# A change to a kernel

A Trainium2 kernel in raw Bass. Each change is traced through the code before it is run; then its result is given, and at the end why.

## The inputs

From the reference program:

~~~python
D_MODEL = 1024
BATCH = 1
SEQ = 512
DEPTH = 2
CHUNK = 64
N_MIXERS = 2
FOX_HEADS = 8
FOX_HEAD_DIM = D_MODEL // FOX_HEADS
Q_BLOCK = 128
RET_HEADS = 4
RET_QK_DIM = D_MODEL // RET_HEADS
RET_V_DIM = 2 * D_MODEL // RET_HEADS
D_FF = -(-8 * D_MODEL // (3 * 256)) * 256
ROPE_BASE = 10000.0
EPS = 1e-6
N_FOX_LAYERS = (DEPTH + 1) // 2
N_RET_LAYERS = DEPTH // 2
N_NSA_LAYERS = (DEPTH + N_MIXERS - 1) // N_MIXERS
N_DIFF_LAYERS = DEPTH // N_MIXERS
REL_BUCKETS = 32
REL_MAX_DIST = 128
N_BIAS_MAPS = 16
NSA_HEADS = 16
NSA_GROUPS = 4
NSA_HPG = NSA_HEADS // NSA_GROUPS
NSA_HEAD_DIM = D_MODEL // NSA_HEADS
NSA_WIDTH = NSA_HEADS * NSA_HEAD_DIM
NSA_KV = NSA_GROUPS * NSA_HEAD_DIM
CMP_BLOCK = 32
CMP_STRIDE = 16
CMP_HIDDEN = 2 * NSA_HEAD_DIM
SEL_BLOCK = 64
SEL_TOPK = 8
WINDOW = 512
NSA_QBLOCK = 64
NSA_SPLIT_SIZES = [NSA_WIDTH] + [NSA_KV] * 6 + [3 * NSA_HEADS, NSA_WIDTH]
NSA_IN = sum(NSA_SPLIT_SIZES)
DIFF_HEADS = 8
DIFF_HALF = D_MODEL // (2 * DIFF_HEADS)
def setup_inputs(seed=0):
    out = dict(first_inputs(seed))
    for name, value in second_inputs(seed + 1).items():
        if name != "x":
            out[name + "_2"] = value
    return out
def setup_inputs(seed=0):
    import zlib
    import numpy as np
    out = dict(_drawn_inputs(seed))
    spreads = {}
    factors = {}
    for name, (base, spread) in spreads.items():
        noise = np.random.default_rng([zlib.crc32(name.encode()), seed]).standard_normal(out[name].shape)
        drawn = base * np.exp(spread * noise) if base else spread * noise
        out[name] = __import__('jax').numpy.asarray(drawn.astype(out[name].dtype))
    for name, factor in factors.items():
        out[name] = (out[name] * factor).astype(out[name].dtype)
    return out
~~~

## The kernel

This version passes the check below. Parts that the changes do not touch are left out, as marked.

~~~python
import math
from contextlib import ExitStack
import numpy as np
import concourse.bass as bass
from concourse import mybir
F32 = mybir.dt.float32
F32R = mybir.dt.float32r
ACT = mybir.ActivationFunctionType
ALU = mybir.AluOpType
AX = mybir.AxisListType
S = 512
D = 1024
# ... lines 13 to 18 left out
RAW_SLOTS, HL_SLOTS = 4, 5
# ... lines 20 to 52 left out
FFG = [(0, 256)] + [(256 + g * 512, 512) for g in range(5)]
SEVENS = (1, 2, 3, 4)
STEPS = (("X", "A11"), ("Y", "S2"), ("W", "S1"), ("X", "A12"), ("Y", "S3"), ("W", "S4"), ("Z", "A22"))
# ... lines 56 to 58 left out
QUADS = ("B11", "B12", "B22", "B21")
# ... lines 60 to 62 left out
UNIT = ("B11", "T1", "T2", "B21", "T3", "B22", "T4")
UNIT_AFTER = {0: (("T1", 0),), 1: (("T1", 1),), 3: (("T2", 0), ("T2", 1)), 4: (("T3", 0),), 5: (("T3", 1),), 6: (("T4", 0),), 7: (("T4", 1),)}
UNIT_STEPS = (("X", "A11"), ("Z", "S1"), ("Y", "S2"), ("X", "A12"), ("Y", "S3"), ("W", "S4"), ("Z", "A22"))
UNIT_BANKS = {"X": (0, 1), "Z": (2, 3), "Y": (4, 5), "W": (6, 7)}
PAIRED_BANKS = (0, 1, 4, 5), (2, 3, 6, 7)
UNIT_PARTS = {"C11": (0, 0), "C12": (0, 1), "C21": (1, 0), "C22": (1, 1)}
def weight_chunks():
    loads, chunks, turn = [], [], [0]
    def slot():
        turn[0] += 1
        return (turn[0] - 1) % RAW_SLOTS
# ... lines 74 to 85 stand in the diff
            for c in range(2):
                chunks.append((2, 512, where[c], form, (n, c)))
    def seven(name, r0, rows, halves):
        first, n = len(loads), len(chunks)
        where = {q: first + k for k, q in enumerate(QUADS)}
# ... lines 91 to 93 left out
        for form in SEVEN:
# ... lines 95 to 99 left out
    def ffn(i):
        def gate_up(g):
            c0, n = FFG[g]
            block8(f"ffi{i}", (c0, n))
            block8(f"ffi{i}", (FF + c0, n))
        def down(g):
            c0, n = FFG[g]
# ... lines 107 to 120 left out
        block8("fox", (b * 512, 512))
# ... lines 122 to 131 stand in the diff
                plain("reto", r0, 2, ((half * 512, 512),))
# ... lines 133 to 145 left out
    block8("diffo", (0, 512))
# ... lines 147 to 152 stand in the diff
DIFF_STEPS = 33
TAIL_PARTS = range(16 * len(DIFF_FILL) - 3, 16 * len(DIFF_FILL))
POST_BANKS = [6, 7, 4, 5]
CMP_BANK = 2
# ... lines 157 to 165 left out
        self.bank = {}
# ... lines 167 to 171 left out
    def up(self, name, *keys, step=1):
        v = self.count.get(name, 0) + step
        self.count[name] = v
        for key in keys:
            self.value[name, key] = v
        self.newest[name.split("_")[0]] = (name, v)
        return self.sem(name), step
    def at(self, name, key):
        if self.counting:
            return self.sem(name), 0
        return self.sem(name), self.value[name, key]
# ... lines 183 to 194 left out
        self.do, self.met = engine, {}
        self.use = self.split = self.held = self.flip = 0
        self.free = {b: [] for b in range(8)}
        self.formed = None
        self.unit = [None, None]
        self.x = [None] * 4
    def wait_ge(self, sem, value):
        if value and self.met.get(id(sem), 0) < value:
            self.met[id(sem)] = value
            self.do.wait_ge(sem, value)
# ... lines 205 to 207 left out
def stage_begins(lane, T, before):
    for engine in ("pe", "act", "dve", "pool"):
        lane.wait_ge(*T.end(engine, before))
class Memory:
    pass
def memory(nc, ctx, I, C, out, scratch, kept):
    M = Memory()
    M.I, M.C, M.scratch = I, C, scratch
    M.kept = kept.rearrange("(t p) n -> p t n", p=128)
    M.x_rows = I["x"][0].rearrange("(t p) n -> p t n", p=128)
    M.out_rows = out[0].rearrange("(t p) n -> p t n", p=128)
    M.W = {
        "fox": I["fox_w_in"][0], "foxo": I["fox_w_out"][0], "ret": I["ret_w_in"][0], "reto": I["ret_w_out"][0],
        "ffi0": I["ffn_w_in"][0], "ffi1": I["ffn_w_in"][1], "ffo0": I["ffn_w_out"][0], "ffo1": I["ffn_w_out"][1],
        "nsa": I["nsa_w_in_2"][0], "nsao": I["nsa_w_out_2"][0], "diff": I["diff_w_in_2"][0], "diffo": I["diff_w_out_2"][0],
    }
    n = [0]
    def sb(stack, name, shape, dt=F32):
        n[0] += 1
        return stack.enter_context(nc.sbuf_tensor(f"{name}_{n[0]}", shape, dt))
    M.bank = [ctx.enter_context(nc.psum_tensor(f"bank{i}", [128, 512], F32)) for i in range(8)]
# ... lines 229 to 233 left out
    M.X = sb(ctx, "x", [128, 4, D])
    M.HTh, M.HTl = sb(ctx, "hTh", [128, 8, S], F32R), sb(ctx, "hTl", [128, 8, S], F32R)
    M.ident = sb(ctx, "ident", [128, 128])
    M.xn = [sb(ctx, "xn", [128, D]) for _ in range(2)]
    M.raw = [sb(ctx, "raw", [128, 1024])[:, :] for _ in range(RAW_SLOTS)]
    M.hl = [(sb(ctx, "wh", [128, 1024], F32R), sb(ctx, "wl", [128, 1024], F32R)) for _ in range(HL_SLOTS)]
    M.smalls = sb(ctx, "smalls", [128, CELLS, 4])
    M.spare = [M.xn[k // 2][:, k % 2 * S:k % 2 * S + S] for k in range(4)]
    def norm_rows(stack, junk=512):
        return sb(stack, "gain", [128, D]), sb(stack, "junk", [128, junk]), sb(stack, "cells", [128, 4, 8])
    M.norm = {}
    with ExitStack() as stack:
        M.norm["n0"] = norm_rows(stack)
        M.factors, M.minus_half, M.nought = sb(stack, "factors", [1, D]), sb(stack, "minus", [1, 128]), sb(stack, "nought", [128, S])
    with ExitStack() as stack:
        f = M.fox = Memory()
        f.qT, f.kT, f.V = sb(stack, "qT", [128, 8, S]), sb(stack, "kT", [128, 8, S]), sb(stack, "V", [128, 4, D])
# ... lines 251 to 263 left out
        f.kept, f.form = [sb(stack, "kept", [128, 2, S]) for _ in range(2)], sb(stack, "form", [128, 1024])
        return f
    with ExitStack() as stack:
        M.ffn = [ffn()]
# ... lines 268 to 271 left out
    with ExitStack() as stack:
        r = M.ret = Memory()
        r.V = sb(stack, "Vr", [128, 4, 2048])
        with ExitStack() as sub:
            r.tmp = [sb(sub, "tmp", [128, 2, S]) for _ in range(2)]
        r.s = forms | {"S4": (sb(stack, "rsh", [128, 4, 256], F32R), sb(stack, "rsl", [128, 4, 256], F32R))}
        r.bst, r.mv, r.cell = sb(stack, "bst", [128, 16, 6]), sb(stack, "mv", [128, 16, 2]), sb(stack, "vcell", [128, 5, 16])
        with ExitStack() as sub:
            r.qk = [sb(sub, "qr", [128, 8, S]), sb(sub, "kr", [128, 8, S])]
            pT0 = sb(sub, "pTr", [128, 4, S])
# ... lines 282 to 293 stand in the diff
        M.form = M.ffn[1].form
        M.gained = [x[:, k:k + 2, :].rearrange("p k c -> p (k c)") for x in (M.ffn[1].sg, M.ffn[1].pr) for k in (0, 2)]
# ... lines 296 to 321 left out
            M.Y = [sb(stack, "Y", [128, 4, D])]
# ... lines 323 to 325 left out
        d.qT, d.kT, d.V, d.Z = (sb(stack, "qd", [128, 8, S]), sb(stack, "kd", [128, 8, S]), sb(stack, "vd", [128, 4, D]),
                                sb(stack, "zd", [128, 8, S]))
# ... lines 328 to 337 left out
        M.Y.append(sb(stack, "Y", [128, 4, D]))
# ... lines 339 to 345 left out
def form_buffer(M, where, name):
# ... lines 347 to 353 stand in the diff
    nk, width, where, form, _ = CHUNKS[n]
    if form is None:
        return M.raw[LOADS[where][5]][:, 0:nk * width]
    if is_unit(n):
        return unit_buffer(M, n, SUMS[form][0] if form in SUMS else form)
    return form_buffer(M, where, SUMS[form][0] if form in SUMS else form)[:, 0:nk * width]
def chunk_loaded(T, n):
    _, _, where, form, first = CHUNKS[n]
    if form in SUMS:
# ... lines 363 to 389 left out
def load_chunk(lane, T, M, n):
    name, r0, nk, cols, _, slot = LOADS[n]
# ... lines 392 to 394 left out
    for c0, k in cols:
        src = M.W[name][r0:r0 + nk * 128, c0:c0 + k].rearrange("(t p) n -> p t n", p=128)
        lane.do.dma_start(view[:, :, a:a + k], src).then_inc(*T.up(f"raw{slot}", n, step=16))
        a += k
def sp_program(sp, T, M):
    at, up = T.at, T.up
    def load_x(t):
# ... lines 402 to 409 stand in the diff
            sp.wait_ge(*at("dve_lo", last))
            if CHUNKS[last][3] is not None:
                sp.wait_ge(*at("dve_form", (CHUNKS[last][4], "T3")))
        load_chunk(sp, T, M, n)
    sp.do.dma_start(M.X[:, 0, 0:512], M.x_rows[:, 0, 0:512]).then_inc(*up("xleft", "x", step=16))
    sp.do.dma_start(M.X[:, 0, 512:1024], M.x_rows[:, 0, 512:1024]).then_inc(*up("x0", "x", step=16))
    sp.do.dma_start(M.factors[:, :], M.I["norm_mix"][0:1, :]).then_inc(*up("ldn0", "row", step=16))
# ... lines 417 to 440 left out
    for half in range(2):
# ... lines 442 to 461 left out
    at, up, I = T.at, T.up, M.I
# ... lines 463 to 496 left out
    at, up, f = T.at, T.up, M.fox
# ... lines 498 to 512 left out
    at, up, b = T.at, T.up, M.bias
# ... lines 514 to 522 left out
def pool_ret(pool, T, M):
    at, up, r = T.at, T.up, M.ret
# ... lines 525 to 531 left out
    for half in range(2):
        for w in range(2):
            for f in (0, 2):
                n, tb = half * 4 + f, r.tmp[c % 2]
                pool.wait_ge(*at("dve_rope", (w, n + 1, "sin")))
                pool.do.tensor_tensor(r.qk[w][:, n, :], r.qk[w][:, n, :], tb[:, 1, :], ALU.subtract).then_inc(*up("pool_rope", (w, n)))
                pool.wait_ge(*at("dve_rope", (w, n + 1, "cos")))
                pool.do.tensor_tensor(r.qk[w][:, n + 1, :], r.qk[w][:, n + 1, :], tb[:, 0, :], ALU.add).then_inc(
                    *up("pool_rope", (w, n + 1), ("pair", c)))
                c += 1
        if half == 0:
# ... lines 543 to 549 stand in the diff
def quarter(x, k, s):
    return x[:, 4 * k:4 * k + 4, 256 * s:256 * s + 256]
def pool_forms(pool, T, M):
    at, up = T.at, T.up
    def step(form, n, a, b, op):
        pool.do.tensor_tensor(M.ret.sum[form], a, b, op).then_inc(*up("pool_s", (form, n)))
        pool.wait_ge(*at("pool_s", (form, n)))
    def h(k, s):
        return quarter(M.HTh, k, s).bitcast(F32)
    def l(k, s):
        return quarter(M.HTl, k, s).bitcast(F32)
    for k in range(0, 8, 4):
        for name, key in turned("n2")(k, None):
            pool.wait_ge(*at(name, key))
    s1, s2, s3, s4 = (M.ret.sum[f] for f in ("S1", "S2", "S3", "S4"))
    step("S1", 0, h(0, 1), h(1, 1), ALU.add)
    step("S1", 1, s1, l(0, 1), ALU.add)
    step("S1", 2, s1, l(1, 1), ALU.add)
# ... lines 568 to 581 stand in the diff
    k, s = {"A11": (0, 0), "A12": (1, 0), "A22": (1, 1), "S3": (0, 1)}[form]
    return quarter(M.HTh, k, s), quarter(M.HTl, k, s)
def pool_nsa(pool, T, M):
    at, up, a, I = T.at, T.up, M.nsa, M.I
# ... lines 586 to 591 left out
    pool.do.dma_start(M.kept, M.X[:, :, :]).then_inc(*up("stx", "kept", step=16))
    def load_bt(h):
        src = bass.AP(tensor=M.scratch.tensor, offset=M.scratch.offset + h * 1024 + 384, ap=[[1, 128], [1, 512]])
# ... lines 595 to 598 left out
    def load_w1(n):
        src = I[f"nsa_cmp_w1_{n}_2"][0].rearrange("(t p) n -> p t n", p=128)
# ... lines 601 to 658 left out
def pool_diff(pool, T, M):
    at, up, d, I = T.at, T.up, M.diff, M.I
# ... lines 661 to 665 left out
    def load_bt(h):
        for m in range(2):
            k = 2 * h + m
            src = bass.AP(tensor=M.scratch.tensor, offset=M.scratch.offset + k * 1024 + 384, ap=[[1, 128], [1, 512]])
# ... lines 670 to 689 left out
    for part, cells in enumerate(OCELLS):
# ... lines 691 to 698 left out
    for name, key in pe.free[b]:
# ... lines 700 to 703 left out
def pe_product(pe, T, M, tag, mode, rows, operand, ready, width, freed, late=None, ahead_of_last=None, banks=None):
# ... lines 705 to 745 left out
    T.bank[tag] = [b]
# ... lines 747 to 750 left out
        for name, key in ready(k, None):
# ... lines 752 to 756 left out
    pe.free[b] = freed(0)
def pe_by_tile(pe, T, M, tags, operand, ready, freed, late=None, closes=None, mode="T", turn_at=3):
# ... lines 759 to 799 left out
    for j, (where, form) in enumerate(STEPS):
# ... lines 801 to 820 left out
def pe_unit(pe, T, M, u, turn):
    at = T.at
    for j, (where, form) in enumerate(UNIT_STEPS):
        n = pe.use
        pe.use += 2
        h, l = ret_form(M, form)
        if form[0] == "S":
            pe.wait_ge(*at("act_rs", form))
            pe.wait_ge(*at("dve_rs", form))
# ... lines 830 to 840 stand in the diff
                pe_bank(pe, T, b)
            elif where in ("X", "Z"):
                pe.wait_ge(*at("act_seed", (u, "Y" if where == "X" else "Z", r)))
            else:
                pe.wait_ge(*at("act_seed", (u, "Y" if j == 2 else "W", r)))
            for c in range(2):
                wh, wl, nk = chunk_views(M, n + c)
                pe_weights(pe, T, n + c)
                for k in range(nk):
                    x, y = h[:, c * nk + k, cols], l[:, c * nk + k, cols]
                    for q, (a, w) in enumerate([(x, wh), (x, wl), (y, wh)]):
                        end = c == 1 and k == nk - 1 and q == 2
                        i = pe.do.matmul(M.bank[b][:, :], a, w[:, k, :], start=j < 2 and c == 0 and k == 0 and q == 0, stop=end,
                                         skip_group_check=True)
                if r == 1 or c == 1:
                    i.then_inc(*T.up("pe_product", *[("ret unit", u, j, r)] * c, *[("chunk", n + c)] * r))
def seven_form(f, g, form):
    a, b = f.ah[g % 2], f.al[g % 2]
    if form in f.s:
# ... lines 860 to 874 left out
    for half in range(2):
# ... lines 876 to 906 left out
    for half in range(2):
# ... lines 908 to 914 left out
        pe.free[bi] = [("act_ht", (norm, t, half)), ("dve_ht", (norm, t, half))]
def dve_frees(name, tag):
    return lambda o: [(name, (tag, o))]
def pe_busy(pe, T, M, times):
    pe.wait_ge(*T.at("dve_half", "nought"))
    for _ in range(times):
# ... lines 921 to 927 left out
        pe.free[b] = [("act_gain", c)]
# ... lines 929 to 941 left out
    at, up, f, h_ = T.at, T.up, M.fox, halves(M)
    ready = turned("n0")
# ... lines 944 to 963 left out
        pe.free[b] = [("dve_max", ("fox", n))]
# ... lines 965 to 971 left out
        pe.free[b] = [("act_pt", ("fox", n))]
# ... lines 973 to 1006 left out
def pe_ffn(pe, T, M, i, late, closes):
    at, up, f, ready, h_ = T.at, T.up, M.ffn[i], turned(late[0]), halves(M)
# ... lines 1009 to 1046 left out
def pe_ret(pe, T, M):
    at, up, r, h_ = T.at, T.up, M.ret, halves(M)
    ready = turned("n2")
    pe.flip ^= 1
    pe_by_tile(pe, T, M, ["ret v0"], h_, ready, lambda tag, o: [("act_out", (tag, o))], late=("n2", {2: (3,)}),
               turn_at=2)
    for half in range(2):
# ... lines 1054 to 1061 stand in the diff
            pe_bank(pe, T, j)
            for w in range(2):
# ... lines 1064 to 1068 left out
            i.then_inc(*up("pe_score", ("ret", h, j)))
            pe.free[j] = [("dve_decay", (h, j))]
    scores(0)
    for h in range(4):
        if h < 3:
            scores(h + 1)
# ... lines 1075 to 1081 stand in the diff
                                 start=j == 0, stop=j == i)
            t.then_inc(*up("pe_pv", ("ret", h, i)))
            pe.free[b] = [("act_y", (h, i))]
    T.note("pe", "ret attention")
    def turn(g):
        banks = T.bank["ret turn", g] = PAIRED_BANKS[g == 2]
        for t in range(4):
            b = banks[t]
            pe_bank(pe, T, b)
            pe.wait_ge(*at("dve_gated", (g, t)))
# ... lines 1092 to 1094 left out
            i.then_inc(*up("pe_turned", ("ret", g, t)))
            pe.free[b] = [("act_ht", ("ret", g, t)), ("dve_ht", ("ret", g, t))]
    def out_group(g):
# ... lines 1098 to 1103 left out
        if g == 3:
            pe_by_tile(pe, T, M, tags, operand, y_ready, lambda tag, o: [("dve_x", (tag, o))], closes=("n3", {1: (0,), 2: (1,), 3: (2,)}))
# ... lines 1106 to 1112 stand in the diff
    out_group(0)
# ... lines 1114 to 1120 left out
def pe_nsa(pe, T, M):
    at, up, a, h_ = T.at, T.up, M.nsa, halves(M)
    ready = turned("n4")
# ... lines 1124 to 1132 left out
    pe.free[b] = [("dve_pe", 1)]
# ... lines 1134 to 1146 left out
        pe.free[b] = [("act_hid", w)]
# ... lines 1148 to 1157 left out
    pe.free[b] = [("dve_gate", "copy")]
# ... lines 1159 to 1164 left out
    pe.free[b] = [("act_kcmp", "hi"), ("dve_kcmp", "lo")]
# ... lines 1166 to 1171 left out
    pe.free[b] = [("dve_vcmp", "values")]
    pe.flip = 1
# ... lines 1174 to 1185 left out
        pe.free[CMP_BANK] = [("dve_cmp", (2 * t + par, 3, "max")) for par in range(2)]
# ... lines 1187 to 1196 left out
        qs, pe.free[b] = slice(i * 128, i * 128 + 128), [("dve_max", ("nsa", n))]
# ... lines 1198 to 1213 left out
        pe.free[b] = [("dve_pt" if nsa_dve(n) else "act_pt", ("nsa", n))]
# ... lines 1215 to 1267 left out
    at, up, d, h_ = T.at, T.up, M.diff, halves(M)
    ready = turned("n5")
# ... lines 1270 to 1276 left out
    pe.free[b] = [("dve_sub", "subln")]
# ... lines 1278 to 1286 left out
        T.bank[tag] = [6, 7, 6, 7]
# ... lines 1288 to 1325 left out
        pe.free[b] = [("act_pt", ("diff", n))]
# ... lines 1327 to 1348 left out
        pe.free[b] = [("dve_pr", k)]
# ... lines 1350 to 1397 left out
    pe.flip = 0
# ... lines 1399 to 1402 left out
def act_split(act, T, M):
    n = act.split
    if n == len(CHUNKS):
        return
    act.split += 1
    src = chunk_source(M, n)
    act.wait_ge(*chunk_loaded(T, n))
    if n >= HL_SLOTS:
        act.wait_ge(*T.at("pe_product", ("chunk", n - HL_SLOTS)))
    nk, width = CHUNKS[n][0:2]
    if width in BESIDE:
        act.wait_ge(*T.at("pool_blank", "beside"))
        act.do.activation(chunk_views(M, n)[0], src.rearrange("p (t n) -> p t n", t=nk), ACT.Copy).then_inc(*T.up("act_hi", n))
        return
    act.do.activation(M.hl[n % HL_SLOTS][0][:, 0:src.shape[1]], src, ACT.Copy).then_inc(*T.up("act_hi", n))
# ... lines 1418 to 1421 left out
def act_product(act, T, M, chunks, n_out=0, take=None):
    for c in range(chunks):
        if c == chunks - 1:
            for o in range(n_out):
                take(o)
        act_split(act, T, M)
def act_by_tile(act, T, M, take=None, late=None):
# ... lines 1429 to 1441 left out
    _, junk, cells = M.norm[norm]
# ... lines 1443 to 1450 left out
    for half in range(2):
# ... lines 1452 to 1456 left out
        for half in range(2):
# ... lines 1458 to 1495 left out
    at, up, f = T.at, T.up, M.fox
    act_by_tile(act, T, M, late=("n0", {1: (2,), 2: (3,)}))
# ... lines 1498 to 1502 left out
        act.do.activation(u, u, ACT.Exp, scale=-1.0).then_inc(*up("act_f", "exp"))
        act.wait_ge(*at("act_f", "exp"))
        act.do.activation(u, u, ACT.Ln, bias=1.0).then_inc(*up("act_f", "ln"))
# ... lines 1506 to 1523 left out
        act.do.activation(buf, buf, ACT.Exp, bias=mx, scale=-1.0, accum_out=sm).then_inc(*up("act_exp", ("fox", n)))
# ... lines 1525 to 1556 left out
    at, up, f = T.at, T.up, M.ffn[i]
# ... lines 1558 to 1574 left out
    def high(g, form):
        act.wait_ge(*at("dve_sum", (i, g, form)))
        act.do.activation(seven_form(f, g, form)[0], seven_sum(f, form), ACT.Copy).then_inc(*up("act_s", (i, g, form)))
# ... lines 1578 to 1608 left out
        for _ in range(3):
# ... lines 1610 to 1656 left out
        for half in range(2):
# ... lines 1658 to 1673 left out
def act_ret(act, T, M):
    at, up, r = T.at, T.up, M.ret
    def take_v(h):
        def take(o):
            if h == 0:
                stage_begins(act, T, "ffn0")
            act.wait_ge(*at("pe_product", (f"ret v{h}", o)))
            act.do.activation(r.V[:, o, h * 512:h * 512 + 512], M.bank[T.bank[f"ret v{h}"][o]][:, :], ACT.Copy).then_inc(
                *up("act_out", (f"ret v{h}", o)))
        return take
# ... lines 1684 to 1690 stand in the diff
            act.wait_ge(*at("stx", "ret"))
        act.do.activation(ret_form(M, form)[0], M.ret.sum[form], ACT.Copy).then_inc(*up("act_rs", form))
    act_by_tile(act, T, M, take_v(0), late=("n2", {2: (3,)}))
    act_product(act, T, M, 4)
    act_product(act, T, M, 4)
    act_product(act, T, M, 4, 4, take_v(1))
    act_split(act, T, M)
    high("S1")
    act_split(act, T, M)
# ... lines 1700 to 1714 stand in the diff
            act.do.activation(r.cell[:, 2, m:m + 1], r.cell[:, 0, m:m + 1], ACT.Sqrt).then_inc(*up("act_yroot", (h, i)))
            act.wait_ge(*at("dve_ycell", (h, i, "shift")))
            act.wait_ge(*at("pe_pv", ("ret", h, i)))
# ... lines 1718 to 1754 stand in the diff
            act.wait_ge(*at("pe_turned", ("ret", g, t)))
# ... lines 1756 to 1767 stand in the diff
                    seed(u, "Y", "X", 0, i)
                if j == 1:
                    keep(u, i)
                if j == 2:
                    seed(u, "W", "Y", 2, i)
                if j == 3:
                    silu(u, "C11", i)
                if j == 4:
# ... lines 1776 to 1786 stand in the diff
            act_product(act, T, M, 2)
# ... lines 1788 to 1798 left out
def act_nsa(act, T, M):
    at, up, a = T.at, T.up, M.nsa
    bank = T.bank
    act_by_tile(act, T, M)
    def take_c(o):
        stage_begins(act, T, "ffn1")
        act.wait_ge(*at("pe_product", ("nsa c", o)))
        for g2 in range(2):
            g, src = 2 * (o % 2) + g2, M.bank[bank["nsa c"][o]][64 * g2:64 * g2 + 64, :]
# ... lines 1808 to 1827 left out
    def hidden(w):
        act.wait_ge(*at("pe_cmp", ("hidden", w)))
        act.wait_ge(*at("dve_pev", w))
        src = M.bank[bank["nsa hidden", w]][:, 0:128].rearrange("p (g c) -> p g c", g=4)[:, :, 0:31]
# ... lines 1832 to 1913 left out
def act_diff(act, T, M):
# ... lines 1915 to 1963 left out
    def silu(k):
        for o in (k, k + 1):
            act.wait_ge(*at("act_z", (f"diff z{o // 4 * 4}", o % 4)))
        act.do.activation(d.Z[:, k:k + 2, :], d.Z[:, k:k + 2, :], ACT.Silu).then_inc(*up("act_silu", ("diff z", k), ("diff z", k + 1)))
    def high(k):
        act.wait_ge(*at("dve_pr", k))
        act.do.activation(M.HTh[:, k, :], d.pr[k], ACT.Copy).then_inc(*up("act_ht", ("diff o", k)))
# ... lines 1971 to 2009 left out
def dve_split(dve, T, M):
    n = dve.split
    if n == len(CHUNKS):
        return
    dve.split += 1
    src = chunk_source(M, n)
    m = src.shape[1]
    wh, wl = M.hl[n % HL_SLOTS]
    dve.wait_ge(*T.at("act_hi", n))
    nk, width = CHUNKS[n][0:2]
    if width in BESIDE:
        h, l, _ = chunk_views(M, n)
        dve.do.tensor_tensor(l, src.rearrange("p (t n) -> p t n", t=nk), h.bitcast(F32), ALU.subtract).then_inc(*T.up("dve_lo", n))
        return
    dve.do.tensor_tensor(wl[:, 0:m], src, wh[:, 0:m].bitcast(F32), ALU.subtract).then_inc(*T.up("dve_lo", n))
    if is_unit(n):
        base = CHUNKS[n][4][0]
        for form, c in UNIT_AFTER.get(n - base, ()):
            dve_unit_sum(dve, T, M, base + c, n, form)
        return
    for form in AFTER.get(CHUNKS[n][3], ()):
        dve_sum(dve, T, M, n, form)
def dve_unit_sum(dve, T, M, n, done, form):
    where, key = CHUNKS[n][2], CHUNKS[n][4]
    x, y = {"T1": ("B12", "B11"), "T2": ("B22", "T1"), "T3": ("B22", "B12"), "T4": ("B21", "T2")}[form]
    for q in (x, y):
        if q in where:
            dve.wait_ge(*T.at(f"raw{LOADS[where[q]][5]}", where[q]))
    dve.wait_ge(*T.at("dve_lo", done))
    if form != "T1":
        dve.wait_ge(*T.at("dve_form", (key, {"T2": "T1", "T3": "T2", "T4": "T2"}[form])))
    if form == "T2":
        dve.wait_ge(*T.at("pe_score", ("ret", 3, 3)))
        if dve.unit[key[1]] is not None:
            dve.wait_ge(*T.at("dve_lo", dve.unit[key[1]]))
            dve.wait_ge(*T.at("dve_form", (CHUNKS[dve.unit[key[1]]][4], "T4")))
        dve.unit[key[1]] = key[0] + 2 * UNIT.index("T2") + key[1]
    buffer = {"T1": "B11", "T2": "form"}
    out, a, b = (unit_buffer(M, n, buffer.get(q, q)) for q in ({"T1": "B11", "T2": "form", "T3": "B12", "T4": "B21"}[form], x, y))
    dve.do.tensor_tensor(out, a, b, ALU.subtract).then_inc(*T.up("dve_form", (key, form)))
def dve_sum(dve, T, M, n, form):
    nk, width, where, own, first = CHUNKS[n]
    x, y = SUMS[form][1:3]
    for q in (x, y):
        if q in where:
            dve.wait_ge(*T.at(f"raw{LOADS[where[q]][5]}", where[q]))
# ... lines 2056 to 2069 left out
def dve_product(dve, T, M, chunks, n_out=0, take=None):
    for c in range(chunks):
        if c == chunks - 1:
            for o in range(n_out):
                take(o)
        dve_split(dve, T, M)
# ... lines 2076 to 2134 left out
def dve_add_and_scale(dve, T, M, norm, tag, half):
    add = dve_add(dve, T, M, tag, half)
# ... lines 2137 to 2180 left out
    def take_v(half):
        def take(o):
            stage_begins(dve, T, "n0")
            dve.wait_ge(*at("pe_product", (f"fox v{half}", o)))
            dve.do.tensor_copy(f.V[:, o, half * 512:half * 512 + 512], M.bank[T.bank[f"fox v{half}"][o]][:, :]).then_inc(
                *up("dve_out", (f"fox v{half}", o)))
        return take
# ... lines 2188 to 2320 left out
    def low(g, form):
        h, l = seven_form(f, g, form)
        dve.wait_ge(*at("act_s", (i, g, form)))
        dve.do.tensor_tensor(l, seven_sum(f, form), h.bitcast(F32), ALU.subtract).then_inc(*up("dve_s", (i, g, form)))
# ... lines 2325 to 2501 left out
def dve_ret(dve, T, M):
    at, up, r = T.at, T.up, M.ret
    cos, sin = r.cs[:, 0, :], r.cs[:, 1, :]
    def take_rope(half, w):
        def take(o):
            n, tag = half * 4 + o, f"ret qk{half}{w}"
            c = 4 * half + 2 * w + o // 2
            ps, tb = M.bank[T.bank[tag][o]][:, :], r.tmp[c % 2]
            stage_begins(dve, T, "ffn0")
            dve.wait_ge(*at("pe_product", (tag, o)))
            dve.wait_ge(*at("ldcs", "turns"))
            if o % 2 == 0:
                dve.do.tensor_tensor(r.qk[w][:, n, :], ps, cos, ALU.mult).then_inc(*up("dve_rope", (w, n, "cos")))
                if c >= 2:
                    dve.wait_ge(*at("pool_rope", ("pair", c - 2)))
                dve.do.tensor_tensor(tb[:, 0, :], ps, sin, ALU.mult).then_inc(*up("dve_rope", (w, n, "sin")))
            else:
                dve.do.tensor_tensor(tb[:, 1, :], ps, sin, ALU.mult).then_inc(*up("dve_rope", (w, n, "sin")))
                dve.do.tensor_tensor(r.qk[w][:, n, :], ps, cos, ALU.mult).then_inc(*up("dve_rope", (w, n, "cos")))
        return take
    dve_by_tile(dve, T, M, late=("n2", {2: (3,)}))
    def low(form):
        h, l = ret_form(M, form)
        dve.wait_ge(*at("act_rs", form))
        dve.do.tensor_tensor(l, M.ret.sum[form], h.bitcast(F32), ALU.subtract).then_inc(*up("dve_rs", form))
    for w in range(2):
        dve_product(dve, T, M, 4, 4, take_rope(0, w))
    dve_product(dve, T, M, 4)
    dve_split(dve, T, M)
    low("S1")
# ... lines 2532 to 2546 stand in the diff
            if h >= 2:
                dve.wait_ge(*at("pe_pv", ("ret", h - 2, 0)))
            elif h == 1:
                for t in (2, 3):
                    dve.wait_ge(*at("pe_turned", ("n2", t, 1)))
            n = 512 - 128 * j
            dve.do.tensor_tensor(r.pT[h % 2][j][:, j * 128:], M.bank[j][:, 0:n], r.DT[:, h, 0:n], ALU.mult).then_inc(*up("dve_decay", (h, j)))
    def normalise(h, i):
# ... lines 2555 to 2562 left out
        dve.do.tensor_scalar(v, var, 1.0, EPS, ALU.mult, ALU.add).then_inc(*up("dve_ycell", (h, i, "v")))
# ... lines 2564 to 2569 left out
        dve.wait_ge(*at("dve_ycell", (key, "half")))
        dve.do.scalar_tensor_tensor(out=o, in0=a, scalar=1.5, in1=y, op0=ALU.add, op1=ALU.mult).then_inc(*up("dve_ycell", (key, "o")))
# ... lines 2572 to 2600 stand in the diff
        ks = slice(g % 2 * 4, g % 2 * 4 + 4)
        for t in range(4):
            ts = slice(t * 128, t * 128 + 128)
            pv = M.bank[T.bank["ret turn", g][t]][:, :].rearrange("p (k c) -> p k c", k=4)
# ... lines 2605 to 2620 stand in the diff
                if j == 5:
                    join(u, "C12", i)
# ... lines 2623 to 2634 stand in the diff
        if g < 2:
# ... lines 2636 to 2642 left out
def dve_nsa(dve, T, M):
    at, up, a, bank = T.at, T.up, M.nsa, T.bank
    def take_v(o):
        stage_begins(dve, T, "ffn1")
        dve.wait_ge(*at("pe_product", ("nsa v", o)))
        dve.do.tensor_copy(a.V[:, o, :], M.bank[bank["nsa v"][o]][:, :]).then_inc(*up("dve_out", ("nsa v", o)))
    def take_c(o):
        dve.wait_ge(*at("act_kvc", o))
        for g2 in range(2):
            g, src = 2 * (o % 2) + g2, M.bank[bank["nsa c"][o]][64 * g2:64 * g2 + 64, :]
# ... lines 2653 to 2680 left out
    for w in range(2):
        src = by_step(M.bank[bank["nsa positions"]][0:64, w * 32:w * 32 + 32])
# ... lines 2683 to 2797 left out
    def take_v(tag, o):
        half = int(tag[-1])
        stage_begins(dve, T, "nsa")
        dve.wait_ge(*at("pe_product", (tag, o)))
        dve.do.tensor_copy(d.V[:, o, half * 512:half * 512 + 512], M.bank[bank[tag][o]][:, :]).then_inc(*up("dve_out", (tag, o)))
# ... lines 2803 to 2857 left out
    def join(n):
        L = 128 * (n % 4 + 1)
        b0, b1, r1 = d.rows[n % 6][:, 0:L], d.seconds[n % 3][:, 0:L], M.smalls[:, (2 * n + 1) % CELLS, 2:3]
        dve.wait_ge(*at("pool_weigh", ("diff", n, 1)))
        if n % 4 == 3:
            dve.wait_ge(*at("dve_weigh", ("diff", n)))
        dve.do.scalar_tensor_tensor(out=b0, in0=b1, scalar=r1, in1=b0, op0=ALU.mult, op1=ALU.add).then_inc(*up("dve_join", n))
# ... lines 2865 to 2889 left out
    def gated(k):
        dve.wait_ge(*at("pe_turned", ("diff o", k)))
        dve.wait_ge(*at("dve_sub", "subln"))
        dve.wait_ge(*at("act_silu", ("diff z", k)))
        dve.do.scalar_tensor_tensor(out=d.pr[k], in0=M.bank[k % 4][:, :], scalar=d.subl[:, k:k + 1], in1=d.Z[:, k, :], op0=ALU.mult,
                                    op1=ALU.mult).then_inc(*up("dve_pr", k))
    def low(k):
        dve.wait_ge(*at("act_ht", ("diff o", k)))
        dve.do.tensor_tensor(M.HTl[:, k, :], d.pr[k], M.HTh[:, k, :].bitcast(F32), ALU.subtract).then_inc(*up("dve_ht", ("diff o", k)))
# ... lines 2899 to 2956 left out
def kernel(**inputs):
# ... lines 2958 to 2961 left out
    for name in NAMES:
        a = np.ascontiguousarray(inputs[name])
        arrays[f"in_{name}"] = a
        I[name] = nc.dram_tensor(f"in_{name}", a.shape, mybir.dt.from_np(a.dtype), kind="ExternalInput").ap()
# ... lines 2966 to 2969 left out
    scratch = nc.dram_tensor("bias_by_lag", [16, 1024], F32, kind="Internal").ap()
# ... lines 2971 to 2974 left out
~~~

## The check

Each version is built for the chip and then run in the instruction-level simulator with its race detector on. The run must end, and the outputs must be finite and agree with the reference within bounds. A version can fail by a data race, a semaphore race, a deadlock, NaN or inf, wrong values, a read of memory that it has not written, or a refusal by the build. The simulator fills memory that was never written with NaN and refuses most reads of bytes that still belong to an earlier tile.

## Change 1, to the kernel above

~~~diff
--- before.py
+++ after.py
@@ -74,12 +74,12 @@
     def plain(name, r0, nk, cols):
         chunks.append((nk, sum(n for _, n in cols), len(loads), None, None))
         loads.append((name, r0, nk, cols, len(chunks) - 1, slot()))
-    def unit(name, c0):
+    def unit(name, c0, more):
         n, where = len(chunks), ({}, {})
         for q in QUADS:
             for c in range(2):
                 where[c][q] = len(loads)
-                at = slot() if q[1] == "1" else RAW_SLOTS + (c if q == "B22" else 2 + c)
+                at = slot() if q[1] == "1" else more + (c if q == "B22" else 2 + c)
                 loads.append((name, 512 * (int(q[1]) - 1) + 256 * c, 2, ((c0 + 512 * (int(q[2]) - 1), 512),),
                               n + 2 * UNIT.index(HELD[q]) + c, at))
         for form in UNIT:
@@ -122,10 +122,10 @@
     block8("foxo", (0, 512))
     block8("foxo", (512, 512))
     ffn(0)
-    for b in (4, 0, 2, 5, 1, 3, 6, 7):
+    for b in (4, 0, 2, 5, 1, 3):
         block8("ret", (b * 512, 512))
-    for b in (8, 10):
-        unit("ret", b * 512)
+    for b in (6, 8, 10):
+        unit("ret", b * 512, RAW_SLOTS if b > 6 else RAW_SLOTS + 4)
     for g in range(4):
         for half in range(2):
             for r0 in range(g * 512, g * 512 + 512, 256):
@@ -147,6 +147,7 @@
     block8("diffo", (512, 512))
     return loads, chunks
 LOADS, CHUNKS = weight_chunks()
+UNITS = sorted({chunk[4][0] for chunk in CHUNKS if isinstance(chunk[4], tuple)})
 BEFORE = [max((m for m in range(n) if LOADS[m][5] == load[5]), default=None) for n, load in enumerate(LOADS)]
 LOWER_READ = ("chunk", next(n for name, r0, _, cols, n, _ in LOADS if (name, r0, cols[0][0]) == ("nsa", 256, 3120)))
 DIFF_FILL = [("diff q4", "F"), ("diff k4", "F"), ("diff v1", "T"), ("diff z0", "F"), ("diff z4", "F")]
@@ -282,12 +283,15 @@
             r.pT = [[pT0[:, j, :] for j in range(4)], M.spare]
             r.sum = {form: x.rearrange("p (k s) -> p k s", k=4) for form, x in (
                 ("S1", pT0[:, 0:2, :].rearrange("p j c -> p (j c)")), ("S2", pT0[:, 2:4, :].rearrange("p j c -> p (j c)")),
-                ("S3", M.xn[1][:, :]), ("S4", pT0[:, 0:2, :].rearrange("p j c -> p (j c)")))}
+                ("S3", pT0[:, 0:2, :].rearrange("p j c -> p (j c)")), ("S4", pT0[:, 2:4, :].rearrange("p j c -> p (j c)")))}
             r.DT, r.cs = sb(sub, "DT", [128, 4, S]), sb(sub, "cs", [128, 2, S])
         M.raw += [sb(stack, "more", [128, 1024])[:, :] for _ in range(4)]
-        r.form = [sb(stack, "rform", [128, 1024]) for _ in range(2)]
+        M.raw += [r.V[:, 2, 1024:2048], r.V[:, 3, 1024:2048], M.xn[0][:, :], M.xn[1][:, :]]
+        gate_forms = [sb(stack, "rform", [128, 1024])[:, :] for _ in range(2)]
+        r.form = [[r.V[:, c, 1024:2048] for c in range(2)], gate_forms, gate_forms]
         r.gs1 = {"C12": M.spare[0:2], "C22": M.spare[2:4]}
-        r.gs, r.p5 = sb(stack, "gs", [128, 8, S]), sb(stack, "p5", [128, 2, S])
+        r.gs, gate_p5 = sb(stack, "gs", [128, 8, S]), sb(stack, "p5", [128, 2, S])
+        r.p5 = [pT0[:, 0:2, :], gate_p5[:, :, :], gate_p5[:, :, :]]
         M.norm["n3"] = norm_rows(stack)
     with ExitStack() as stack:
         M.ffn.append(ffn())
@@ -347,7 +351,7 @@
     return M.form[:, :] if name == "form" else M.raw[LOADS[where[name]][5]]
 def unit_buffer(M, n, name):
     where, c = CHUNKS[n][2], CHUNKS[n][4][1]
-    return M.ret.form[c][:, :] if name == "form" else M.raw[LOADS[where[name]][5]]
+    return M.ret.form[UNITS.index(CHUNKS[n][4][0])][c] if name == "form" else M.raw[LOADS[where[name]][5]]
 def is_unit(n):
     return isinstance(CHUNKS[n][4], tuple)
 def chunk_source(M, n):
@@ -402,8 +406,13 @@
         sp.do.dma_start(M.X[:, t, :], M.x_rows[:, t, :]).then_inc(*up(f"x{t}", "x", step=16))
     def load_weights(n):
         slot = LOADS[n][5]
-        if BEFORE[n] is None and slot >= RAW_SLOTS:
+        if BEFORE[n] is None and RAW_SLOTS <= slot < RAW_SLOTS + 4:
             sp.wait_ge(*at("pe_score", ("ret", 3, 3)))
+        if BEFORE[n] is None and slot >= RAW_SLOTS + 4:
+            stage_begins(sp, T, "ffn0")
+            for t in (2, 3):
+                for half in range(2):
+                    sp.wait_ge(*at("pe_turned", ("n2", t, half)))
         if BEFORE[n] is not None:
             last = LOADS[BEFORE[n]][4]
             sp.wait_ge(*at("act_hi", last))
@@ -543,7 +552,7 @@
             pool_forms(pool, T, M)
     T.note("pool", "ret attention")
     T.note("pool", "ret gates")
-    pool.wait_ge(*at("pe_product", ("ret unit", 1, 2, 1)))
+    pool.wait_ge(*at("pe_product", ("ret unit", 2, 2, 1)))
     for t in range(4):
         pool.do.dma_start(M.X[:, t, :], M.kept[:, t, :]).then_inc(*up(f"ldx{t}", ("back", "ret"), step=16))
     T.note("pool", "ret")
@@ -568,14 +577,12 @@
     step("S2", 0, s1, h(0, 0), ALU.subtract)
     step("S2", 2, s2, l(0, 0), ALU.subtract)
     pool.wait_ge(*at("dve_rs", "S1"))
-    step("S4", 0, h(1, 0), s2, ALU.subtract)
-    step("S4", 2, s4, l(1, 0), ALU.add)
-    for t in (2, 3):
-        for half in range(2):
-            pool.wait_ge(*at("pe_turned", ("n2", t, half)))
     step("S3", 0, h(0, 0), h(0, 1), ALU.subtract)
     step("S3", 1, s3, l(0, 0), ALU.add)
     step("S3", 2, s3, l(0, 1), ALU.subtract)
+    pool.wait_ge(*at("dve_rs", "S2"))
+    step("S4", 0, h(1, 0), s2, ALU.subtract)
+    step("S4", 2, s4, l(1, 0), ALU.add)
 def ret_form(M, form):
     if form in M.ret.s:
         return [x[:, :, :] for x in M.ret.s[form]]
@@ -830,11 +837,11 @@
         for r in range(2):
             if j == 6 and r == 1:
                 for i in range(2):
-                    pe.free[UNIT_BANKS["X"][i]] = [("act_silu", ("ret g", u, "C11", i))]
+                    pe.free[UNIT_BANKS["X"][i]] = [("act_unit", (u, "C11", i))]
                     pe.free[UNIT_BANKS["Y"][i]] = [("act_seed", (u, "Z", i)), ("dve_unit", (u, "C22", i))]
                     pe.free[UNIT_BANKS["W"][i]] = [("dve_unit", (u, "C12", i))]
-                    pe.free[UNIT_BANKS["Z"][i]] = [("act_silu", ("ret g", u, "C21", i))]
-                if u == 1:
+                    pe.free[UNIT_BANKS["Z"][i]] = [("act_unit", (u, "C21", i))]
+                if u == 2:
                     turn()
             b, cols = UNIT_BANKS[where][r], slice(r * 128, r * 128 + 128)
             if j < 2:
@@ -1054,8 +1061,11 @@
         for w in range(2):
             pe_product(pe, T, M, f"ret qk{half}{w}", "F", 8, h_, ready, 512,
                        lambda o: [("dve_rope", (w, half * 4 + o, "sin")), ("dve_rope", (w, half * 4 + o, "cos"))])
-        pe_product(pe, T, M, f"ret v{1 + half}", "T", 8, h_, ready, 512, dve_frees("act_out", f"ret v{1 + half}"))
-    pe_product(pe, T, M, "ret v3", "T", 8, h_, ready, 512, dve_frees("act_out", "ret v3"))
+        if half == 0:
+            pe_product(pe, T, M, "ret v1", "T", 8, h_, ready, 512, dve_frees("act_out", "ret v1"))
+            pe.flip ^= 1
+    assert T.bank["ret qk11"] == [4, 5, 6, 7]
+    pe_unit(pe, T, M, 0, None)
     def scores(h):
         for j in range(4):
             n = 512 - 128 * j
@@ -1075,7 +1085,10 @@
         for i in (3, 2, 1, 0):
             b = 4 + i
             pe_bank(pe, T, b)
-            pe.wait_ge(*at("act_out", (f"ret v{h}", 3)))
+            if h < 2:
+                pe.wait_ge(*at("act_out", (f"ret v{h}", 3)))
+            else:
+                pe.wait_ge(*(at("act_unit", (0, "C21", 1)) if h == 2 else at("dve_unit", (0, "C12", 1))))
             for j in range(i + 1):
                 pe.wait_ge(*at("dve_decay", (h, j)))
                 t = pe.do.matmul(M.bank[b][:, :], r.pT[h % 2][j][:, i * 128:i * 128 + 128], r.V[:, j, h * 512:h * 512 + 512],
@@ -1106,7 +1119,7 @@
             return
         for half, tag in enumerate(tags):
             pe_product(pe, T, M, tag, "T", 4, operand, y_ready, 512, dve_frees("dve_x", tag), banks=PAIRED_BANKS[half ^ (g == 2)])
-    for u in range(2):
+    for u in (1, 2):
         pe_unit(pe, T, M, u, lambda: turn(0))
     pe.flip = 0
     T.note("pe", "ret gates")
@@ -1684,7 +1697,7 @@
     def high(form):
         act.wait_ge(*at("pool_s", (form, 2)))
         if form == "S3":
-            act.wait_ge(*at("pe_product", ("ret v3", 3)))
+            act.wait_ge(*at("pe_product", ("ret qk11", 3)))
         elif form == "S4":
             act.wait_ge(*at("pool_rope", ("pair", 7)))
         else:
@@ -1700,15 +1713,60 @@
     high("S2")
     act_product(act, T, M, 2)
     act_product(act, T, M, 4)
-    act_product(act, T, M, 4, 4, take_v(2))
-    high("S4")
-    act_product(act, T, M, 2)
-    for o in range(4):
-        take_v(3)(o)
+    def gs(u, q, i):
+        return r.gs1[q][i] if u == 1 and q in r.gs1 else r.gs[:, 4 * UNIT_PARTS[q][0] + 2 * UNIT_PARTS[q][1] + i, :]
+    def bank(where, i):
+        return M.bank[UNIT_BANKS[where][i]][:, :]
+    def seed(u, to, of, j, i):
+        act.wait_ge(*at("pe_product", ("ret unit", u, j, i)))
+        if to == "Z":
+            act.wait_ge(*at("act_seed", (u, "p5", i)))
+        elif u == 0:
+            for part in ("sin", "cos"):
+                act.wait_ge(*at("dve_rope", (1, UNIT_BANKS[to][i], part)))
+        elif u == 1:
+            act.wait_ge(*at("act_y", (3, UNIT_BANKS[to][i] - 4)))
+        else:
+            act.wait_ge(*at("dve_unit", (u - 1, "C22" if to == "Y" else "C12", i)))
+        if to == "Y" and u == 2:
+            act.wait_ge(*at("act_seed", (u - 1, "Z", i)))
+        act.do.activation(bank(to, i), bank(of, i), ACT.Copy).then_inc(*up("act_seed", (u, to, i)))
+    def keep(u, i):
+        act.wait_ge(*at("pe_product", ("ret unit", u, 1, i)))
+        if u == 0:
+            act.wait_ge(*at("dve_rs", "S3"))
+        if u == 2:
+            act.wait_ge(*at("dve_unit", (u - 1, "C12", i)))
+            act.wait_ge(*at("dve_unit", (u - 1, "C22", i)))
+        act.do.activation(r.p5[u][:, i, :], bank("Z", i), ACT.Copy).then_inc(*up("act_seed", (u, "p5", i)))
+    def values(q, i):
+        t = 2 * UNIT_PARTS[q][0] + i
+        act.wait_ge(*at("pe_product", ("ret unit", 0, 3 if q == "C11" else 6, i)))
+        for c in range(2):
+            act.wait_ge(*at("dve_form", (CHUNKS[UNITS[0] + c][4], "T4")))
+            act.wait_ge(*at("dve_lo", UNITS[0] + 2 * UNIT.index("B22") + c))
+        act.do.activation(r.V[:, t, 1024:1536], bank("X" if q == "C11" else "Z", i), ACT.Copy).then_inc(*up("act_unit", (0, q, i)))
     high("S3")
+    act_split(act, T, M)
+    for j in range(7):
+        for i in range(2):
+            if j == 0:
+                seed(0, "Y", "X", 0, i)
+            if j == 1:
+                keep(0, i)
+            if j == 2:
+                seed(0, "W", "Y", 2, i)
+            if j == 3:
+                values("C11", i)
+            if j == 4:
+                seed(0, "Z", "Y", 4, i)
+            if (j, i) < (6, 1):
+                act_split(act, T, M)
+        if j == 2:
+            high("S4")
+    for i in range(2):
+        values("C21", i)
     for h in range(4):
-        if h == 2:
-            act_split(act, T, M)
         for i in (3, 2, 1, 0):
             m = h * 4 + i
             act.wait_ge(*at("dve_ycell", (h, i, "v")))
@@ -1718,37 +1776,16 @@
             act.do.activation(r.V[:, i, h * 512:h * 512 + 512], M.bank[4 + i][:, :], ACT.Identity, bias=r.cell[:, 4, m:m + 1],
                               scale=r.cell[:, 3, m:m + 1]).then_inc(*up("act_y", (h, i)))
     T.note("act", "ret attention")
-    def gs(u, q, i):
-        return r.gs1[q][i] if u == 0 and q in r.gs1 else r.gs[:, 4 * UNIT_PARTS[q][0] + 2 * UNIT_PARTS[q][1] + i, :]
-    def bank(where, i):
-        return M.bank[UNIT_BANKS[where][i]][:, :]
-    def seed(u, to, of, j, i):
-        act.wait_ge(*at("pe_product", ("ret unit", u, j, i)))
-        if to == "Z":
-            act.wait_ge(*at("act_seed", (u, "p5", i)))
-        elif u == 0:
-            act.wait_ge(*at("act_y", (3, UNIT_BANKS[to][i] - 4)))
-        else:
-            act.wait_ge(*at("dve_unit", (u - 1, "C22" if to == "Y" else "C12", i)))
-        if to == "Y" and u:
-            act.wait_ge(*at("act_seed", (u - 1, "Z", i)))
-        act.do.activation(bank(to, i), bank(of, i), ACT.Copy).then_inc(*up("act_seed", (u, to, i)))
-    def keep(u, i):
-        act.wait_ge(*at("pe_product", ("ret unit", u, 1, i)))
-        if u:
-            act.wait_ge(*at("dve_unit", (u - 1, "C12", i)))
-            act.wait_ge(*at("dve_unit", (u - 1, "C22", i)))
-        act.do.activation(r.p5[:, i, :], bank("Z", i), ACT.Copy).then_inc(*up("act_seed", (u, "p5", i)))
     def silu(u, q, i):
         if q in ("C11", "C21"):
             act.wait_ge(*at("pe_product", ("ret unit", u, 3 if q == "C11" else 6, i)))
-            if u:
-                act.wait_ge(*at("dve_gated", (2 * (u - 1) + UNIT_PARTS[q][1], 2 * UNIT_PARTS[q][0] + i)))
+            if u == 2:
+                act.wait_ge(*at("dve_gated", (UNIT_PARTS[q][1], 2 * UNIT_PARTS[q][0] + i)))
             src = bank("X" if q == "C11" else "Z", i)
         else:
             act.wait_ge(*at("dve_unit", (u, q, i)))
             src = gs(u, q, i)
-        act.do.activation(gs(u, q, i), src, ACT.Silu).then_inc(*up("act_silu", ("ret g", u, q, i)))
+        act.do.activation(gs(u, q, i), src, ACT.Silu).then_inc(*up("act_unit", (u, q, i)))
     def turn(g):
         ks = slice(g % 2 * 4, g % 2 * 4 + 4)
         for t in range(4):
@@ -1756,12 +1793,12 @@
             act.do.activation(M.HTh[:, ks, t * 128:t * 128 + 128], M.bank[T.bank["ret turn", g][t]][:, :].rearrange("p (k c) -> p k c", k=4),
                               ACT.Copy).then_inc(*up("act_ht", ("ret", g, t)))
     act_split(act, T, M)
-    for u in range(2):
+    for u in (1, 2):
         for j in range(7):
             if j == 6:
                 for i in range(2):
                     silu(u, "C12", i)
-                if u:
+                if u == 2:
                     turn(0)
             for i in range(2):
                 if j == 0:
@@ -1776,11 +1813,11 @@
                     seed(u, "Z", "Y", 4, i)
                 if j == 5:
                     silu(u, "C22", i)
-                if j == 6 and u == 0:
+                if j == 6 and u == 1:
                     silu(u, "C21", i)
                 act_split(act, T, M)
     for i in range(2):
-        silu(1, "C21", i)
+        silu(2, "C21", i)
     T.note("act", "ret gates")
     for g in range(3):
         for _ in range(2):
@@ -2532,15 +2569,41 @@
     dve_split(dve, T, M)
     low("S2")
     dve_product(dve, T, M, 2, 4, take_rope(1, 0))
-    dve_product(dve, T, M, 4, 4, take_rope(1, 1))
     dve_product(dve, T, M, 4)
-    low("S4")
-    dve_product(dve, T, M, 2)
+    for o in range(4):
+        take_rope(1, 1)(o)
+    def gs(u, q, i):
+        if u == 0:
+            return r.V[:, 2 * UNIT_PARTS[q][0] + i, 1536:2048]
+        return r.gs1[q][i] if u == 1 and q in r.gs1 else r.gs[:, 4 * UNIT_PARTS[q][0] + 2 * UNIT_PARTS[q][1] + i, :]
+    def join(u, q, i):
+        dve.wait_ge(*at("act_seed", (u, "Z", i)) if q == "C22" else at("pe_product", ("ret unit", u, 5, i)))
+        dve.wait_ge(*at("act_seed", (u, "p5", i)))
+        if u == 0:
+            for c in range(2):
+                dve.wait_ge(*at("dve_form", (CHUNKS[UNITS[0] + c][4], "T4")))
+        if u == 1:
+            dve.wait_ge(*at("pe_pv", ("ret", 3, 0)))
+        dve.do.tensor_tensor(gs(u, q, i), r.p5[u][:, i, :], M.bank[UNIT_BANKS["Y" if q == "C22" else "W"][i]][:, :], ALU.add).then_inc(
+            *up("dve_unit", (u, q, i)))
+    dve_split(dve, T, M)
+    for j in range(7):
+        dve_split(dve, T, M)
+        if j == 0:
+            low("S3")
+        if j < 6:
+            dve_split(dve, T, M)
+        if j == 2:
+            low("S4")
+        for i in range(2):
+            if j == 4:
+                join(0, "C22", i)
+            if j == 5:
+                join(0, "C12", i)
     def decay(h):
         if h == 0:
             dve.wait_ge(*at("dve_rs", "S4"))
-        elif h == 1:
-            dve.wait_ge(*at("dve_rs", "S3"))
+            dve.wait_ge(*at("dve_unit", (0, "C12", 1)))
         for j in range(4):
             dve.wait_ge(*at("pe_score", ("ret", h, j)))
             dve.wait_ge(*at("lddt", "decay"))
@@ -2572,29 +2635,17 @@
         dve.wait_ge(*at("dve_ycell", (key, "o")))
         dve.do.scalar_tensor_tensor(out=nm, in0=mean, scalar=-1.0, in1=o, op0=ALU.mult, op1=ALU.mult).then_inc(*up("dve_ycell", (h, i, "shift")))
     decay(0)
-    low("S3")
     for h in range(4):
         if h < 3:
             decay(h + 1)
-        if h == 2:
-            dve_split(dve, T, M)
         for i in (3, 2, 1, 0):
             normalise(h, i)
     T.note("dve", "ret attention")
-    def gs(u, q, i):
-        return r.gs1[q][i] if u == 0 and q in r.gs1 else r.gs[:, 4 * UNIT_PARTS[q][0] + 2 * UNIT_PARTS[q][1] + i, :]
-    def join(u, q, i):
-        dve.wait_ge(*at("act_seed", (u, "Z", i)) if q == "C22" else at("pe_product", ("ret unit", u, 5, i)))
-        dve.wait_ge(*at("act_seed", (u, "p5", i)))
-        if u == 0:
-            dve.wait_ge(*at("pe_pv", ("ret", 3, 0)))
-        dve.do.tensor_tensor(gs(u, q, i), r.p5[:, i, :], M.bank[UNIT_BANKS["Y" if q == "C22" else "W"][i]][:, :], ALU.add).then_inc(
-            *up("dve_unit", (u, q, i)))
     def gated(u, q):
         for i in range(2):
-            h, o = 2 * u + UNIT_PARTS[q][1], 2 * UNIT_PARTS[q][0] + i
+            h, o = 2 * (u - 1) + UNIT_PARTS[q][1], 2 * UNIT_PARTS[q][0] + i
             ys = r.V[:, o, h * 512:h * 512 + 512]
-            dve.wait_ge(*at("act_silu", ("ret g", u, q, i)))
+            dve.wait_ge(*at("act_unit", (u, q, i)))
             dve.wait_ge(*at("act_y", (h, o)))
             dve.do.tensor_tensor(ys, ys, gs(u, q, i), ALU.mult).then_inc(*up("dve_gated", (h, o)))
     def turn(g):
@@ -2605,16 +2656,16 @@
             dve.wait_ge(*at("act_ht", ("ret", g, t)))
             dve.do.tensor_tensor(M.HTl[:, ks, ts], pv, M.HTh[:, ks, ts].bitcast(F32), ALU.subtract).then_inc(*up("dve_ht", ("ret", g, t)))
     dve_split(dve, T, M)
-    for u in range(2):
+    for u in (1, 2):
         for j in range(7):
-            if j == 6 and u:
+            if j == 6 and u == 2:
                 turn(0)
             dve_split(dve, T, M)
             dve_split(dve, T, M)
-            if j == 2 and u:
-                gated(0, "C21")
-            if j == 4 and u == 0:
-                gated(0, "C11")
+            if j == 2 and u == 2:
+                gated(1, "C21")
+            if j == 4 and u == 1:
+                gated(1, "C11")
             for i in range(2):
                 if j == 4:
                     join(u, "C22", i)
@@ -2623,12 +2674,12 @@
     T.note("dve", "ret gates")
     dve.x = [("back", "ret")] * 4
     for q in ("C22", "C12"):
-        gated(0, q)
+        gated(1, q)
     for g in range(3):
         for half in range(2):
             if g == 0:
                 for q in (("C11", "C21"), ("C22", "C12"))[half]:
-                    gated(1, q)
+                    gated(2, q)
             dve_product(dve, T, M, 2, 4, dve_add(dve, T, M, f"ret out{g} {half}", half))
         if g == 0:
             turn(1)
~~~

### Trace

1. Hunks in order.
- `unit(name, c0, more)`: B12/B22 load slots become a parameter.
- Chunk list: `block8` loses column blocks 6 and 7; `unit` now runs for 6, 8, 10, with slots 8..11 for block 6.
- `UNITS`: new list of the three unit bases.
- Memory: the S3 sum moves into `pT0` and the S4 sum to `pT0[:, 2:4, :]`; four new `M.raw` views (two of `r.V`, two of `xn`); `r.form` and `r.p5` per unit.
- `unit_buffer`: "form" indexed by unit and c.
- `load_weights`: the pe_score wait only for slots 4..7; stage and pe_turned waits for 8..11.
- `pool_ret`: wait on unit 2. `pool_forms`: S3 before S4.
- `pe_unit`: `act_silu` becomes `act_unit`. `pe_ret`: a flip, an assert, `pe_unit(..., 0, None)` before `scores`, pv waits for heads 2 and 3.
- `act_ret`: `seed`, `keep`, `values` and the unit 0 loop come before attention; `silu` renumbered.
- `dve_ret`: unit 0 loop with `low("S3")`, `low("S4")`, `join`; renumbered gates.

2. Slots. `RAW_SLOTS` is 4, four "more" tiles fill 4..7, and the new views are 8, 9 (V rows t=2,3, columns 1024:2048) and 10, 11 (xn[0], xn[1]). `more` is 8 for block 6, so B22 goes to 8+c and B12 to 10+c. Each view is 1024 words per partition, equal to a `raw` tile. Only `("T1": "B11", "T2": "form", "T3": "B12", "T4": "B21")` are rewritten, so T3 lands in xn and T2 in V rows t=0,1.

3. First DMA into these slots: can it meet old bytes? `stage_begins(sp, T, "ffn0")` waits for the four engines' end of the earlier stage, and the pe_turned waits for t=2,3 of n2 cover the transposes that read `xn`. That closes it for both aliases.

4. Pool forms. S3 overwrites the S1 sum after `pool.wait_ge(*at("dve_rs", "S1"))`, and the S2 steps that read `s1` were each waited for in `step`. S4 overwrites S2's bytes after the wait on `("dve_rs", "S2")`; its first step reads and writes the same elements in place. HTh's quarter (0,1) is overwritten by `high("S3")` only after `("ret qk11", 3)`, the last full-width reader. `rsh`, which shares memory with `r.tmp`, still waits for `("pair", 7)`.

5. `p5[0]` is `pT0[:, 0:2, :]`, the S3 sum. `keep(0, i)` waits for `("dve_rs", "S3")`, so the sum has been read. `decay(0)` writes `pT0` again after `("dve_unit", (0, "C12", 1))`, the last `join` reading p5. No conflict remains there.

6. Split counts. Six blocks of four chunks precede unit 0. ACT adds one split before the loop and 13 inside, 14 in all, then one more before unit 1: one split of additional lead. DVE adds 1+13+1, the same. The initial lead lies in left-out lines. `values("C11", 0)` waits for the lo half of unit chunks 10 and 11 at j=3. By then ACT has split lead + 1 + 6 chunks, so the lead must be at least 5; `HL_SLOTS = 5` makes that plausible. The printed lines leave this unproved, and nothing is rested on it.

7. With lead 5, does a split wait on itself? At (2,1) ACT splits chunk 11, which waits for the product of chunk 6 (j=3). PE's j=3 needs `act_seed (0,"Y",r)`, given at j=0. Under that lead ACT can proceed as far as the products do.

8. DVE during unit 0, first trips. `dve_split` calls `dve_unit_sum` because `is_unit(n)` is true for block 6 too. `UNIT_AFTER`: after unit chunk 0, T1 for c=0; after 1, T1 for c=1; after 3, T2 for both c. T1 waits for its raw loads and `dve_lo`; nothing blocks.

9. T2 for unit 0. The function, which no hunk touches, runs:
`if form == "T2": dve.wait_ge(*T.at("pe_score", ("ret", 3, 3)))`.
Is this wait satisfiable here? In the old order both units were consumed after retention attention, so the scores were ahead of T2's consumer. Now PE's program has `pe_unit(pe, T, M, 0, None)` and only afterwards `scores(0)`, with `scores(3)` issued in the h=2 trip. The key's value is the counter after the last ret score, which that point precedes.

10. Does another line bypass the wait? The condition tests the form alone, with no unit number. `wait_ge` skips only a value of zero or one already met on DVE. The value of ("ret", 3, 3) exceeds every earlier ret score, and no earlier DVE wait can have met it, since the scores have not run. In counting mode `at` gives 0, but the real build uses the value.

11. Can PE reach `scores(3)` without T2? `UNIT_STEPS` j=2 is `("Y", "S2")`, whose weights are T2, chunks 4 and 5. `pe_weights` is not printed in full, but those weights are split by `dve_split` on the same DVE stream, stuck ahead of chunk 4, so their low half cannot be made. PE also consumes DVE work further on: `scores(h+1)` and pv need `dve_decay`, issued by DVE after the whole unit 0 loop. Even with j=2 let through, pv would wait on `("dve_decay", (h, j))`, and `scores(3)` follows pv of heads 0 and 1.

12. The cycle: DVE at T2 of unit 0 waits for PE's score (3,3); PE's score (3,3) follows pv, which needs `decay` on DVE, later in program order than T2. The engines' streams are in order, so nothing behind the DVE wait can run. Values and schedule do not alter it. If the lead is 5, DVE stands there even earlier, during the qk11 splits, which then also withholds `take_rope(1, 1)`.

13. Remaining places. The sp wait for slots 4..7 on pe_score (3,3) concerns units 1 and 2 and is harmless by itself. `dve.unit[c]` bookkeeping only adds waits for later units. The `assert T.bank["ret qk11"] == [4, 5, 6, 7]` depends on flip values in left-out lines; the added `pe.flip ^= 1` looks made for it. Pv for head 2 waits on `("act_unit", (0, "C21", 1))` and head 3 on `("dve_unit", (0, "C12", 1))`, the last writers of those columns.

14. Weighing. The aliases and form moves close by printed waits. The unchanged pe_score wait in T2 now precedes the work it waits for, on every schedule. The assert and the split lead are open but weaker. The forecast is a deadlock in the retention stage, with DVE held at T2 of unit 0.

Verdict before the run: it deadlocks (chance of passing: 4 in 100).

### Result

The version deadlocked.

~~~text
DeadlockException: Deadlock detected!
simulate(): machine quiescent with 10 timeline(s) still parked — deadlock:
  Core 0: PE waits for ACT, ACT waits for DVE, DVE waits for PE.
  Core 0: PE is stuck at I-4046 (EventSemaphore, just before kernel.py:860): s_act_seed (Sem139) is 0 and must be >= 1. ACT I-12249 (Activation, kernel.py:1733) would add 1, but comes 5 instructions after I-12241, where ACT is stuck; 23 more instructions would add to it.
  Core 0: ACT is stuck at I-12241 (EventSemaphore, just before kernel.py:1430): s_dve_form (Sem196) is 18 and must be >= 19. DVE I-15541 (TensorTensor, kernel.py:2086) would add 1, but DVE is stuck at it; 37 more instructions would add to it.
  Core 0: DVE is stuck at I-15541 (TensorTensor, kernel.py:2086): s_pe_score (Sem117) is 32 and must be >= 48. PE I-4200 (Matmult, kernel.py:1077) would add 1, but comes 135 instructions after I-4046, where PE is stuck; 207 more instructions would add to it.
  Core 0: SP is stuck at I-20100 (DMACopy, kernel.py:401): s_dve_form (Sem196) is 18 and must be >= 21. DVE I-15541 (TensorTensor, kernel.py:2086) would add 1, but DVE is stuck at it; 37 more instructions would add to it.
  Core 0: PL
~~~

## Trying a fix

Steps 9 to 12 found it: DVE holds T2 of unit 0 (s_pe_score 32, needs 48); ACT needs s_dve_form 19, PE s_act_seed 1. Unit 0's form lies in r.V, so only units 1 and 2 need the wait. Their early splits must also follow score (3,3).

~~~diff
--- before.py
+++ after.py
@@ -1761,5 +1761,5 @@
             if j == 4:
                 seed(0, "Z", "Y", 4, i)
-            if (j, i) < (6, 1):
+            if (j, i) < (5, 1):
                 act_split(act, T, M)
         if j == 2:
@@ -1768,4 +1768,6 @@
         values("C21", i)
     for h in range(4):
+        if h == 2:
+            act_split(act, T, M)
         for i in (3, 2, 1, 0):
             m = h * 4 + i
@@ -2077,5 +2079,6 @@
         dve.wait_ge(*T.at("dve_form", (key, {"T2": "T1", "T3": "T2", "T4": "T2"}[form])))
     if form == "T2":
-        dve.wait_ge(*T.at("pe_score", ("ret", 3, 3)))
+        if key[0] != UNITS[0]:
+            dve.wait_ge(*T.at("pe_score", ("ret", 3, 3)))
         if dve.unit[key[1]] is not None:
             dve.wait_ge(*T.at("dve_lo", dve.unit[key[1]]))
@@ -2589,8 +2592,9 @@
     dve_split(dve, T, M)
     for j in range(7):
-        dve_split(dve, T, M)
+        if j < 6:
+            dve_split(dve, T, M)
         if j == 0:
             low("S3")
-        if j < 6:
+        if j < 5:
             dve_split(dve, T, M)
         if j == 2:
@@ -2639,4 +2643,6 @@
         if h < 3:
             decay(h + 1)
+        if h == 2:
+            dve_split(dve, T, M)
         for i in (3, 2, 1, 0):
             normalise(h, i)
~~~

Unit 0's T2 no longer waits for later scores. With a likely lead of five, twelve splits before attention stop at unit 1's chunk 2; chunk 3 and its T2 follow decay(3), as before the change, and chunk 4 follows attention. That also removes the extra split of lead. The lead rests on left-out lines, and a race over the aliases of r.V or xn may still show, so the odds are moderate. Chance of passing: 66 in 100.

The patched version passed the check.

The pass confirms the T2 cure and a DVE lead of at most five: a sixth chunk would put unit 1's T2 before `decay(0)` again. The lead was guessed from left-out lines. The patch, not run on a chip, cures the fault and keeps unit 0 ahead of attention. It gives up splitting unit 1's chunks 3 and 4 that early. The split hunks were not tested alone. The sentence above that the early splits of units 1 and 2 must follow score (3,3) is too broad. Only the DVE split that carries unit 1's T2, and what comes after it or waits for it, must stand behind the work that score (3,3) needs, here up to `decay(2)`; with a lead of five, the patch splits unit 1's chunks 0 to 2 before attention.

## Why change 1 failed

In-order streams need every awaited count raised by work that does not stand behind the wait. Before the change the T2 wait was safe: both units were multiplied after attention, and with a lead of five DVE reached the first T2 only after `decay(3)`. It guards the form buffers of the gate units, while `r.form` puts unit 0's in `r.V`.

The split counts follow the same rule. The failing version removes seven splits and adds fourteen while the chunks before the gates grow by six, so the lead grows by one. With a lead of five, its fourteen splits before `decay(0)` reach chunk 4 of unit 1. Chunk 3 brings that unit's T2, whose B22 load on SP and whose own wait both need score (3,3). That is a second deadlock behind the first; it follows from the count and was not run alone.

The rule comes from the code and the message. The Trainium skill's page "Debugging Trainium Hangs" lists unsatisfiable waits as a cause of hangs, so a chip would hang too.

The trace in hindsight. The forecast was right. Steps 9 to 12 decided it: the untouched T2 wait, met on DVE before PE issues any ret score. The cycle in step 12 runs through `decay`; the message closes it sooner, through ACT's split of chunk 4 and the missing seed, which step 11 did not name.

Steps 1 and 2 misread the slots: the ones that become a parameter are those of B21 and B22, not B12 and B22. `at = slot() if q[1] == "1"` keeps B12 in slots 0 to 3; B21 goes to 10+c, so T4 lands in `xn`, not T3.

Steps 6, 7 and part of 12 rested on a lead of 5 from left-out lines. The pass of the patched version bears it out: its `values("C11", 0)` still asks for chunk 11, which needs at least 5. Step 6 counted the extra split but drew nothing from it.

Step 13 says that the load wait for slots 4..7 concerns units 1 and 2 and is harmless. It is met only where `BEFORE[n] is None`, which is unit 1. In the failing version unit 1's T2 comes before `decay(0)` and needs B22 from such a slot, so that wait would have held too. The result also settles the doubt over the assert: the build got past it.

To carry over. When a unit of work is moved ahead of a stage, list every wait inside the helpers it shares with the units that stay behind, the untouched ones included, and check that each awaited key is still raised by work that does not stand, directly or through another engine, behind the wait. Then recount the split lead at every wait on a later chunk, and at the point where the next stage begins.
